# A change to a kernel

A Trainium2 kernel in raw Bass. Each change is traced through the code before it is run; then its result is given, and at the end why.

## The inputs

From the reference program:

~~~python
D_MODEL = 1024
BATCH = 1
SEQ = 1024
DEPTH = 1
SSM_EXPAND = 2
SSM_D_INNER = SSM_EXPAND * D_MODEL
SSM_HEAD_DIM = 64
SSM_HEADS = SSM_D_INNER // SSM_HEAD_DIM
SSM_GROUPS = 8
SSM_STATE = 128
SSM_CONV = 4
SSM_CHUNK = 256
SSM_XBC = SSM_D_INNER + 2 * SSM_GROUPS * SSM_STATE
SC_WIDTH = D_MODEL
SC_CONV = 3
D_IN_PROJ = SSM_D_INNER + SSM_XBC + SSM_HEADS + 4 * SC_WIDTH
SPLIT_Z = SSM_D_INNER
SPLIT_XBC = SPLIT_Z + SSM_XBC
SPLIT_DT = SPLIT_XBC + SSM_HEADS
SPLIT_SCB = SPLIT_DT + SC_WIDTH
SPLIT_SCC = SPLIT_SCB + SC_WIDTH
SPLIT_SCX = SPLIT_SCC + SC_WIDTH
N_BRANCH = 2
DN_ALPHA = (2 * DEPTH) ** 0.25
DN_BETA = (8 * DEPTH) ** -0.25
LN_EPS = 1e-5
RMS_EPS = 1e-5
DT_MIN = 1e-3
DT_MAX = 1e-1
kernel_name = "hybrid_ssd_shortconv_gated_merge"
_drawn_inputs = setup_inputs
def setup_inputs(seed: int = 0) -> dict:
    key = jax.random.key(seed)
    ks = jax.random.split(key, 20)
    f32 = jnp.float32
    nrm = lambda k, shape, sc: jax.random.normal(k, shape, f32) * sc
    u_dt = jax.random.uniform(ks[7], (DEPTH, SSM_HEADS), f32)
    dt0 = jnp.exp(u_dt * (math.log(DT_MAX) - math.log(DT_MIN)) + math.log(DT_MIN))
    dt_bias = dt0 + jnp.log(-jnp.expm1(-dt0))
    return {
        "x": nrm(ks[0], (BATCH, SEQ, D_MODEL), 1.0),
        "c": nrm(ks[1], (BATCH, D_MODEL), 1.0),
        "w_mod": nrm(ks[2], (DEPTH, D_MODEL, 3 * D_MODEL), 0.5 * D_MODEL ** -0.5),
        "b_mod": nrm(ks[3], (DEPTH, 3 * D_MODEL), 0.01),
        "w_in": nrm(ks[4], (DEPTH, D_MODEL, D_IN_PROJ), D_MODEL ** -0.5),
        "conv_ssm_w": nrm(ks[5], (DEPTH, SSM_CONV, SSM_XBC), SSM_CONV ** -0.5),
        "conv_ssm_b": nrm(ks[6], (DEPTH, SSM_XBC), 0.01),
        "dt_bias": dt_bias,
        "a_log": jnp.log(jax.random.uniform(ks[8], (DEPTH, SSM_HEADS), f32, 1.0, 16.0)),
        "d_skip": 1.0 + nrm(ks[9], (DEPTH, SSM_HEADS), 0.1),
        "ssm_norm_w": 1.0 + nrm(ks[10], (DEPTH, SSM_D_INNER), 0.1),
        "conv_sc_w": nrm(ks[11], (DEPTH, SC_CONV, SC_WIDTH), SC_CONV ** -0.5),
        "w_branch_a": nrm(ks[12], (DEPTH, SSM_D_INNER, D_MODEL), DN_BETA * SSM_D_INNER ** -0.5),
        "w_branch_b": nrm(ks[13], (DEPTH, SC_WIDTH, D_MODEL), DN_BETA * SC_WIDTH ** -0.5),
        "w_gate": nrm(ks[14], (DEPTH, D_MODEL, N_BRANCH * D_MODEL), D_MODEL ** -0.5),
        "b_gate": nrm(ks[15], (DEPTH, N_BRANCH * D_MODEL), 0.01),
        "w_out": nrm(ks[16], (DEPTH, D_MODEL, D_MODEL), DN_BETA * D_MODEL ** -0.5),
        "ln_g": 1.0 + nrm(ks[17], (DEPTH, D_MODEL), 0.1),
        "ln_b": nrm(ks[18], (DEPTH, D_MODEL), 0.01),
    }
def setup_inputs(seed=0):
    import zlib
    import numpy as np
    out = dict(_drawn_inputs(seed))
    spreads = {}
    factors = {'b_mod': 8.0,
     'conv_ssm_b': 8.0,
     'd_skip': 8.0,
     'ssm_norm_w': 6.386,
     'b_gate': 30.065,
     'ln_b': 5.848}
    for name, (base, spread) in spreads.items():
        noise = np.random.default_rng([zlib.crc32(name.encode()), seed]).standard_normal(out[name].shape)
        drawn = base * np.exp(spread * noise) if base else spread * noise
        out[name] = __import__('jax').numpy.asarray(drawn.astype(out[name].dtype))
    for name, factor in factors.items():
        out[name] = (out[name] * factor).astype(out[name].dtype)
    return out
~~~

## The kernel

This version passes the check below. Parts that the changes do not touch are left out, as marked.

~~~python
import concourse.bass as bass
from concourse import mybir
F32 = mybir.dt.float32
F32R = mybir.dt.float32r
ALU = mybir.AluOpType
ACT = mybir.ActivationFunctionType
P = 128
SEQ = 1024
D = 1024
KT = D // P
TT = SEQ // P
HALF = 512
INNER = 2 * D
GROUPS = 8
GW = INNER // GROUPS
HEADS = 32
HPG = HEADS // GROUPS
HD = 64
# ... lines 19 to 30 left out
SC_W = CONV_B + 32
B_MOD = SC_W + 24
B_GATE = B_MOD + 24
NORM_W = B_GATE + 16
C_VEC = NORM_W + 16
N_PAR = C_VEC + 8
U_C, U_C2, U_DT, U_B0 = 0, 32, 48, 49
# ... lines 38 to 85 left out
def build(nc, x, c, w_mod, b_mod, w_in, conv_ssm_w, conv_ssm_b, dt_bias, a_log, d_skip,
# ... lines 87 to 89 left out
    def place(name, shape, dt=F32, offset=None):
        size = 4
        for n in shape[1:]:
            size *= n
        size = (size + 31) // 32 * 32
        where = base[0] if offset is None else offset
        if offset is None:
            base[0] += size
        return nc.alloc_sbuf_tensor_at(name, shape, dt, offset=where)
    K = 1024
    u_base = base[0]
    u_hi = place("u_hi", [P, KT, SEQ], F32R)
    u_lo = place("u_lo", [P, KT, SEQ], F32R)
# ... lines 103 to 110 left out
    ones = place("ones", [P, P])
    par = place("par", [P, N_PAR])
# ... lines 113 to 121 left out
    shift = place("shift", [P, 8])
    scale1 = place("scale1", [P, 8])
    gate_col = place("gate_col", [P, 8])
    eps = place("eps", [P, 2])
# ... lines 126 to 131 stand in the diff
    dt_t = place("dt_t", [P, TT, HEADS])
    decay_in = place("decay_in", [P, TT, HEADS])
    to_end = place("to_end", [P, TT, HEADS])
    chunk_decay = place("chunk_decay", [P, TT, HEADS])
# ... lines 136 to 143 left out
        return place(name, shape, dt, offset=r0 + int(kb * K))
    xt = place("xt", [P, TT, D], F32, offset=a32)
    wm = in_r("wm", [P, KT, 2048], 0)
    uf = in_r("uf", [P, 2, HALF], 64)
    rows = in_r("rows", [P, 2, P], 68)
    alog_row = in_r("alog_row", [P, HEADS], 69)
    wg = place("wg", [P, KT, 1024], F32, offset=a32)
# ... lines 151 to 188 left out
    lng_b = in_r("lng_b", [P, D], 36)
    lnb_b = in_r("lnb_b", [P, D], 40)
# ... lines 191 to 194 left out
    xr = in_r("xr", [P, 2, D], 44)
    res = in_r("res", [P, D], 52)
    ob = in_r("ob", [P, 2, D], 56)
    wo0_hi = in_r("wo0_hi", [P, D], 68, F32R)
    wo0_lo = in_r("wo0_lo", [P, D], 72, F32R)
    wo_hi = place("wo_hi", [P, KT, D], F32R, offset=u_base)
    wo_lo = place("wo_lo", [P, KT, D], F32R, offset=u_base + 32 * K)
    wo = [(wo0_hi[:], wo0_lo[:])] + [(wo_hi[:, k, :], wo_lo[:, k, :]) for k in range(1, KT)]
    assert base[0] <= r0 and r0 + 76 * K <= nc.sbuf_usable_end, (base[0], r0)
    dense = [nc.alloc_psum_tensor(f"dense{k}", [P, 512], F32) for k in range(4)]
    tb = [nc.alloc_psum_tensor(f"tb{k}", [P, 512], F32) for k in range(2)]
    pb = nc.alloc_psum_tensor("pb", [P, 512], F32)
    yb = nc.alloc_psum_tensor("yb", [P, 512], F32)
    banks8 = dense + tb + [pb, yb]
    S = nc.alloc_semaphore
    x_in = [S("x_in0"), S("x_in1")]
    wm_in = [S(f"wm_in{k}") for k in range(4)]
    wg_in = S("wg_in")
    rows_in = S("rows_in")
    heads_in = S("heads_in")
# ... lines 215 to 223 left out
    p_filled, p_free = S("p_filled"), S("p_free")
    y_filled, y_free = S("y_filled"), S("y_free")
    consts = S("consts")
    par_ready = S("par_ready")
    ln_s = S("ln_steps")
    ln_sqrt = S("ln_sqrt")
    mod_filled = S("mod_filled")
    mod_s = S("mod_steps")
    uhi_s = S("u_hi_written")
    ulo_s = S("u_lo_written")
    sc_s = S("sc_steps")
    sc_tanh = S("sc_tanh")
    gslot_s = S("gate_slot_written")
# ... lines 237 to 242 stand in the diff
    conv_tanh = S("conv_tanh")
    yhi_s = S("y_hi_written")
    xw_s = S("x_weighted")
# ... lines 246 to 261 left out
    def x_fill(q):
        return q // 8 * 4 + q % 4, q // 4 % 2
# ... lines 264 to 269 left out
    def w_cols(w, col, width=P):
        v = at(col)
        cols = w[:, v.c:v.c + width] if v.k == 0 else w[:, bass.ds(nc.sync.snap(v.val()), width)]
        return cols.rearrange("(k p) f -> p k f", p=P)
# ... lines 274 to 289 left out
    wa, wb, wout = w_branch_a[0], w_branch_b[0], w_out[0]
    def units_b(g):
        if at(g).k == 0 and at(g).c == 0:
# ... lines 293 to 298 stand in the diff
            def load(n, src):
                n = at(n)
                wait(sp, lo_done, n + (-1))
# ... lines 302 to 315 left out
            for t in range(2):
                sp.dma_start(xt[:, 4 * t:4 * t + 4, :],
                             x[0, 512 * t:512 * (t + 1), :].rearrange("(t p) d -> p t d", p=P)
                             ).then_inc(x_in[t], 16)
            for dst, src in ((dtb_row, dt_bias), (alog_row, a_log), (d_row, d_skip)):
                sp.dma_start(dst[:], src.partition_broadcast(P).rearrange("p a d -> p (a d)")).then_inc(heads_in, 16)
            for k in (0, 2, 1, 3):
                sp.dma_start(wm[:, :, 512 * k:512 * (k + 1)],
                             w_cols(wmod, 512 * k, 512)).then_inc(wm_in[k], 16)
            def sc_units(b):
                for j, start in enumerate((SCC_COL, SCX_COL, SCG_COL, SCB_COL)):
                    load(b * 4 + U_C + j, w_cols(win, b * P + start))
                    if b.k == 0 and j == 3:
                        sp.wait_ge(filled, 16)
                        sp.dma_start(wg[:], w_cols(wmod, 2048, 1024)).then_inc(wg_in, 16)
            run(sp, sc_units, 0, 8, peel=1)
            def c2_units(f):
                for j in range(2):
                    load(f * 2 + U_C2 + 2 * j, w_cols(wgate, f * P + D + j * P))
# ... lines 335 to 337 left out
            load(U_DT, w_cols(win, DT_COL))
# ... lines 339 to 385 left out
        def _(act):
            nc_act = nc.scalar
            def split_hi(n, done):
                n = at(n)
                wait(act, w_in_s[n.mod(2)], (n.over(2) if n.k else Lin(n.c // 2)) * 16 + 16)
                wait(act, filled, done)
                nc_act.copy(w_hi[:, n.mod(4), :], raw[:, n.mod(2), :]).then_inc(hi_done, 1)
            act.wait_ge(t_filled, 1)
# ... lines 394 to 405 stand in the diff
                if q % 8 == 0:
                    act.wait_ge(mod_s, q // 4 + 2)
                if q >= 2:
                    act.wait_ge(ulo_s, q - 1)
                nc_act.activation(uf[:, q % 2, :], dense[q % 4][:], ACT.Identity, bias=shift[:, kt:kt + 1],
# ... lines 411 to 416 stand in the diff
                    if t == 0 and b.k == 0:
                        act.wait_ge(ulo_s, 16)
                    elif t == 0:
                        wait(act, sc_s, b * 6)
                    wait(act, filled, q + t + 1)
                    nc_act.copy(cv[:, HALF * t:HALF * (t + 1)],
                                dense[bank_of(q + t)][:]).then_inc(evac[bank_of(q + t)], 1)
                split_hi(n + 4, q + 2)
                split_hi(n + 5, q + 4)
                for t in range(2):
                    wait(act, filled, q + 4 + t + 1)
                    nc_act.activation(sg[:, HALF * t:HALF * (t + 1)], dense[bank_of(q + 4 + t)][:],
                                      ACT.Tanh, scale=0.5).then_inc(sc_tanh, 1)
                split_hi(n + 6, q + 6)
                split_hi(n + 7, q + 8)
# ... lines 432 to 438 left out
            def c2_pair(f):
                for j in range(2):
# ... lines 441 to 445 left out
                    for t in range(2):
# ... lines 447 to 450 left out
                        nc_act.activation(tgb[:, HALF * t:HALF * (t + 1)], dense[bank_of(q + t)][:],
                                          ACT.Tanh, scale=0.5, bias=gate_slot[:, j:j + 1]
                                          ).then_inc(evac[bank_of(q + t)], 1)
                    split_hi(n + 4, q + 2)
                    split_hi(n + 5, q + 4)
            run(act, c2_pair, 0, 8, step=2, peel=1)
            store_mb(Lin(7), 1)
            for t in range(2):
                act.wait_ge(filled, Q_DT + t + 1)
                nc_act.copy(dt_raw[:, HALF * t:HALF * (t + 1)],
                            dense[(Q_DT + t) % 4][0:32, :]).then_inc(evac[(Q_DT + t) % 4], 1)
            split_hi(U_DT + 4, Q_DT + 2)
            def dt_acts():
                act.wait_ge(dts, 1)
                nc_act.activation(dtv[2][:], dtv[1][:], ACT.Exp, scale=-1.0).then_inc(dta, 1)
                act.wait_ge(dts, 2)
                nc_act.activation(dtv[4][:], dtv[3][:], ACT.Ln).then_inc(dta, 1)
            def decay_acts():
                act.wait_ge(t_filled, 3)
                flat = "p c h -> p (c h)"
                nc_act.activation(decay_in[:].rearrange(flat), tb[0][:, 0:256], ACT.Exp).then_inc(dta, 1)
                nc_act.activation(to_end[:].rearrange(flat), tb[0][:, 256:512], ACT.Exp).then_inc(dta, 1)
                nc_act.copy(acum[:].rearrange(flat), tb[0][:, 0:256]).then_inc(t_free, 1)
                for k in range(2):
                    act.wait_ge(t_filled, 4 + k)
                    nc_act.copy(acum_t[:, HALF * k:HALF * (k + 1)], tb[(3 + k) % 2][0:32, :]).then_inc(t_free, 1)
                act.wait_ge(t_free, 5)
                act.dma_start(acum_dram, acum_t[:]).then_inc(acum_stored, 16)
                act.wait_ge(p_filled, 2)
                nc_act.activation(chunk_decay[:].rearrange(flat), pb[:, 0:256], ACT.Exp).then_inc(p_free, 1)
            def group(g):
# ... lines 482 to 498 left out
                def tanh(u):
                    src = (bf, cf, xf[0], xf[1])[u]
                    wait(act, conv_s, conv0 + (5 * u + 4))
                    nc_act.activation(th[:], src[:], ACT.Tanh).then_inc(conv_tanh, 1)
# ... lines 503 to 543 left out
                for k in range(6):
# ... lines 545 to 548 left out
                    nc_act.copy(dst, src).then_inc(t_free, 1)
# ... lines 550 to 560 left out
                def decay(ck):
# ... lines 562 to 564 left out
                    for h in range(HPG):
                        nc_act.activation(exp_s[:, ck % 2, h, :], acb[:, ck // 2 % 2, h, P * (ck % 2):P * (ck % 2 + 1)],
                                          ACT.Relu, scale=-1.0, bias=ac_g[:, ck, h:h + 1]).then_inc(exp_ready, 1)
# ... lines 568 to 592 left out
            def gate_tanh(f):
                q = Q_D + 2 * f if f else Q_D0
                for t in range(2):
# ... lines 596 to 598 left out
                    nc_act.activation(tga[:, f % 2, HALF * t:HALF * (t + 1)], dense[(q + t) % 4][:], ACT.Tanh,
                                      scale=0.5, bias=gate_half[:, f:f + 1]).then_inc(evac[(q + t) % 4], 1)
            gate_tanh(0)
            split_hi(U_D0 + 4, Q_TAIL)
            for k in range(4):
                t, j = k // 2, k % 2
                act.wait_ge(t_filled, T_TAIL + k + 1)
                nc_act.activation(y_hi[:, j, HALF * t:HALF * (t + 1)], tb[(T_TAIL + k) % 2][:], ACT.Copy,
                                  scale=par[:, NORM_W + 14 + j:NORM_W + 15 + j]).then_inc(yhi_s, 1)
            split_hi(U_TAIL + 4, Q_D + 2)
            split_hi(U_TAIL + 5, Q_D + 2)
            for f in range(KT):
                if f + 1 < KT:
                    gate_tanh(f + 1)
                if 1 <= f + 1 < 4:
                    split_hi(U_D + f + 5, Q_D + 2 * f + 4)
                if f == 2:
                    for b in range(2):
                        act.wait_ge(t_filled, T_TAIL + 5 + b)
                        nc_act.copy(gate_b[:, 512 * b:512 * (b + 1)], tb[(T_TAIL + b) % 2][:]).then_inc(gateb_s, 1)
                act.wait_ge(mix_s, 3 * f + 2)
                nc_act.copy(mix_hi[:, f, :], mt[:]).then_inc(mixhi_s, 1)
                if f == KT - 2:
                    act.wait_ge(w_in_s[U_E % 2], 16 * (U_E // 2 + 1))
                    nc_act.copy(wo[0][0], raw[:, U_E % 2, :]).then_inc(hi_done, 1)
            for k in range(1, KT):
# ... lines 625 to 627 left out
                nc_act.copy(wo[k][0], raw[:, n % 2, :]).then_inc(hi_done, 1)
            for t in range(TT):
                act.wait_ge(fin_s, FIN * t + 6)
                nc_act.activation(rstd_e[:], aggr_e[:, 1:2], ACT.Sqrt, bias=eps[:, 0:1]).then_inc(fin_sqrt, 1)
        @block.gpsimd
        def _(pool):
            g_ = nc.gpsimd
            g_.memset(ones[:], 1.0).then_inc(consts, 1)
            g_.memset(eps[:, 0:1], LN_EPS).then_inc(consts, 1)
            g_.memset(eps[:, 1:2], 4 * RMS_EPS).then_inc(consts, 1)
            pool.wait_ge(consts, 3)
            g_.affine_select(out=ident[:], in_=ones[:], compare_op=ALU.is_equal, fill=0.0, base=0,
                             pattern=[[-1, P]], channel_multiplier=1).then_inc(consts, 1)
            g_.affine_select(out=tri[:], in_=ones[:], compare_op=ALU.is_ge, fill=0.0, base=0,
                             pattern=[[1, P]], channel_multiplier=-1).then_inc(consts, 1)
            g_.affine_select(out=strict[:], in_=ones[:], compare_op=ALU.is_gt, fill=0.0, base=0,
                             pattern=[[-1, P]], channel_multiplier=1).then_inc(consts, 1)
            def split_lo(n, dst=None):
                n = at(n)
                wait(pool, hi_done, n + 1)
                hi = w_hi[:, n.mod(4), :] if dst is None else wo[dst][0]
                lo = w_lo[:, n.mod(4), :] if dst is None else wo[dst][1]
                g_.tensor_tensor(lo, raw[:, n.mod(2), :], hi, ALU.subtract).then_inc(lo_done, 1)
# ... lines 651 to 665 stand in the diff
            def group(g):
                first = g.k == 0
                n0, q0, _ = units_b(g)
                for j in range(4):
                    split_lo(n0 + 4 + j)
# ... lines 671 to 673 left out
                for ck in range(TT):
                    if not first and ck == 2:
                        split_lo(n0 + 8)
                        split_lo(n0 + 9)
# ... lines 678 to 680 left out
                    def weigh(dst, w, n=1):
                        g_.tensor_tensor(dst[:, ck % 2, :].rearrange("p (h d) -> p h d", h=HPG), x4,
# ... lines 683 to 690 left out
                split_lo(n0 + e)
                split_lo(n0 + e + 1)
            run(pool, group, 0, GROUPS, peel=1)
            for n in range(U_D0 + 4, U_E):
                split_lo(n)
            for k in range(KT):
                split_lo(U_E + k, dst=k)
        @block.vector
        def _(dve):
            v = nc.vector
            for t in range(2):
                dve.wait_ge(x_in[t], 16)
                for j in range(4):
# ... lines 704 to 724 stand in the diff
                v.tensor_tensor(shift[:, h], bank[:, 0:4], par[:, B_MOD + 4 * k:B_MOD + 4 * k + 4],
                                ALU.add).then_inc(mod_s, 1)
# ... lines 727 to 737 stand in the diff
                    dve.wait_ge(consts, 7)
                    dve.wait_ge(par_ready, 3)
                for t in range(2):
                    wait(dve, evac[bank_of(q + t)], use_of(q + t) + 1)
                    wait(dve, filled, q + 2 + t + 1)
                    v.tensor_tensor(prod[:, 2 + HALF * t:2 + HALF * (t + 1)], cv[:, HALF * t:HALF * (t + 1)],
# ... lines 744 to 747 left out
                for k in (1, 0):
                    wait(dve, sc_s, b * 6 + (2 - k))
                    v.scalar_tensor_tensor(out=cv[:], in0=prod[:, k:k + SEQ], scalar=col(sc_half, b + 8 * k),
                                           in1=cv[:], op0=ALU.mult, op1=ALU.add).then_inc(sc_s, 1)
                for t in range(2):
                    h = slice(HALF * t, HALF * (t + 1))
                    wait(dve, sc_tanh, b * 2 + (t + 1))
                    v.scalar_tensor_tensor(out=sg[:, h], in0=sg[:, h], scalar=1.0, in1=dense[bank_of(q + 4 + t)][:],
                                           op0=ALU.add, op1=ALU.mult).then_inc(evac[bank_of(q + 4 + t)], 1)
                for t in range(2):
                    h = slice(HALF * t, HALF * (t + 1))
# ... lines 759 to 765 left out
                v.tensor_tensor(cv[:], cv[:], sg[:], ALU.mult).then_inc(sc_s, 1)
                wait(dve, sc_s, b * 6 + 4)
                v.tensor_scalar(tile_of(hb_hi, b), cv[:], 1.0, None, ALU.mult).then_inc(sc_s, 1)
# ... lines 769 to 777 stand in the diff
                    q = f * 4 + Q_C2 + 4 * j
                    if f.k:
                        wait(dve, stored[j], (f.over(2)) * 16)
                    for t in range(2):
                        h = slice(HALF * t, HALF * (t + 1))
                        wait(dve, evac[bank_of(q + t)], use_of(q + t) + 1)
                        wait(dve, filled, q + 2 + t + 1)
                        v.scalar_tensor_tensor(out=mb[:, j, h], in0=tgb[:, h], scalar=1.0,
# ... lines 786 to 791 stand in the diff
                dve.wait_ge(heads_in, 48)
                v.tensor_tensor(dtv[0][:], tb[1][:, 0:256].rearrange("p (c h) -> p c h", c=TT), bc,
                                ALU.add).then_inc(t_free, 1)
# ... lines 795 to 797 left out
                dve.wait_ge(dta, 2)
                v.tensor_scalar(dtv[3][:], dtv[2][:], 1.0, None, ALU.add).then_inc(dts, 1)
                dve.wait_ge(dts, 2)
                v.tensor_scalar(dtv[5][:], dtv[3][:], -1.0, None, ALU.add).then_inc(dts, 1)
                dve.wait_ge(dts, 3)
                v.tensor_tensor(dtv[6][:], dtv[2][:], dtv[5][:], ALU.subtract).then_inc(dts, 1)
# ... lines 804 to 808 left out
                v.tensor_tensor(dtv[8][:], dtv[8][:], dtv[6][:], ALU.add).then_inc(dts, 1)
                dve.wait_ge(dts, 8)
                dve.wait_ge(dta, 3)
                v.tensor_tensor(dt_t[:], dtv[8][:], dtv[4][:], ALU.add).then_inc(dts, 1)
                dve.wait_ge(dts, 9)
                v.scalar_tensor_tensor(out=a_t[:], in0=dt_t[:], scalar=-1.0,
                                       in1=exp_a[:].unsqueeze(1).broadcast_to([P, TT, HEADS]),
                                       op0=ALU.mult, op1=ALU.mult).then_inc(dts, 1)
            def y_lo_part(g, t0, k):
                t, j = k // 2, k % 2
                h = slice(HALF * t, HALF * (t + 1))
                wait(dve, yhi_s, (g + (-1)) * 4 + (k + 1))
                v.scalar_tensor_tensor(out=y_lo[:, j, h], in0=tb[t_bank(t0 + k)][:], scalar=col(par, g * 2 + (NORM_W - 2 + j)),
                                       in1=y_hi[:, j, h], op0=ALU.mult, op1=ALU.subtract).then_inc(t_free, 1)
            def add_ya(q, s):
                t, f = s // 8, s % 8
                h = slice(HALF * t, HALF * (t + 1))
                wait(dve, filled, q + 1)
                v.tensor_tensor(ya[:, f, h], ya[:, f, h], dense[bank_of(q)][:],
                                ALU.add).then_inc(evac[bank_of(q)], 1)
            def group(g):
# ... lines 830 to 832 left out
                def group_params():
                    v.tensor_scalar(ac_g[:], heads_of(acum, slice(None), g), 1.0, None, ALU.mult).then_inc(gpar_s, 1)
                    v.tensor_scalar(dt_g[:], heads_of(dt_t, slice(None), g), 1.0, None, ALU.mult).then_inc(gpar_s, 1)
                    v.tensor_scalar(te_g[:], heads_of(to_end, slice(None), g), 1.0, None, ALU.mult).then_inc(gpar_s, 1)
                    v.tensor_scalar(d_g[:], col(d_row, g * HPG, HPG), 1.0, None, ALU.mult).then_inc(gpar_s, 1)
                if not first:
                    v.tensor_scalar(nw_g[:], col(par, g * 2 + (NORM_W - 2), 2), 1.0, None, ALU.mult).then_inc(nw_s, 1)
# ... lines 840 to 845 left out
                def taps(u):
# ... lines 847 to 851 left out
                    v.tensor_scalar(dst[:], cin[:, 3:3 + SEQ], col(conv_half, blk + 96), col(conv_half, blk + 128),
                                    ALU.mult, ALU.add).then_inc(conv_s, 1)
                    for k in (2, 1, 0):
                        wait(dve, conv_s, conv0 + (5 * u + 3 - k))
                        v.scalar_tensor_tensor(out=dst[:], in0=cin[:, k:k + SEQ], scalar=col(conv_half, blk + 32 * k),
                                               in1=dst[:], op0=ALU.mult, op1=ALU.add).then_inc(conv_s, 1)
                def silu(u):
                    dst = (bf, cf, xf[0], xf[1])[u]
                    wait(dve, conv_tanh, g * 4 + (u + 1))
                    v.scalar_tensor_tensor(out=dst[:], in0=th[:], scalar=1.0, in1=dst[:],
                                           op0=ALU.add, op1=ALU.mult).then_inc(conv_s, 1)
# ... lines 863 to 894 left out
                def combine(ck):
# ... lines 896 to 899 left out
                    add = dx[:, ck % 2, :]
                    if ck:
# ... lines 902 to 906 left out
                        v.tensor_tensor(yt[:], yt[:], dx[:, ck % 2, :], ALU.add).then_inc(comb_s, 1)
                        wait(dve, comb_s, k + 2)
                        add = yt[:]
                    v.tensor_tensor(yt[:], yb[:, GW:2 * GW], add, ALU.add).then_inc(y_free, 1)
# ... lines 911 to 916 left out
                for ck in range(TT):
                    k = (item + ck) * 3
                    last = ck == TT - 1
                    wait(dve, p_filled, item + (ck + P_B + 1))
                    wait(dve, ssd_s, k)
                    v.tensor_tensor(cbm[:], pb[:, 0:P], tri[:],
                                    ALU.mult).then_inc(p_free if last else ssd_s, 1)
                    wait(dve, exp_ready, (item + (ck + 1)) * 5)
                    wait(dve, y_filled, item + (ck - 1))
                    wait(dve, *((p_free, item + (ck + P_B + 1)) if last else (ssd_s, k + 1)))
                    v.tensor_tensor(m_t[:, ck % 2, :, :], exp_s[:, ck % 2, :, :],
                                    cbm[:].unsqueeze(1).broadcast_to([P, HPG, P]),
                                    ALU.mult).then_inc(ssd_s, 3 if last else 2 if ck == 0 else 1)
                    if ck:
                        wait(dve, y_filled, item + ck)
                    if ck == 0:
                        v.tensor_copy(state[:, 0, :], pb[:, GW:2 * GW]).then_inc(p_free, 1)
                    elif not last:
                        wait(dve, p_free, item + (ck + P_B))
# ... lines 936 to 940 left out
                        v.tensor_tensor(state[:, ck % 2, :], sdec[:], pb[:, GW:2 * GW], ALU.add).then_inc(p_free, 1)
# ... lines 942 to 945 left out
                    v.scalar_tensor_tensor(out=sz[:], in0=tz[:], scalar=1.0, in1=dense[bank_of(zq + ck)][:, 0:GW],
                                           op0=ALU.add, op1=ALU.mult).then_inc(evac[bank_of(zq + ck)], 1)
# ... lines 948 to 959 left out
            for k in range(KT):
                if k == 0:
                    dve.wait_ge(p_free, 1)
                v.tensor_scalar(diag[:, k, :], ident[:], gate_col[:, k:k + 1], 0.5, ALU.mult,
                                ALU.mult).then_inc(diag_s, 1)
            for f in range(KT):
# ... lines 966 to 977 left out
                v.tensor_tensor(mt[:], mt[:], mixb[:, f % 2, :], ALU.add).then_inc(mix_s, 1)
                dve.wait_ge(mixhi_s, f + 1)
                v.tensor_tensor(mix_lo[:, f, :], mt[:], mix_hi[:, f, :], ALU.subtract).then_inc(mix_s, 1)
            dve.wait_ge(gateb_s, 2)
            dve.wait_ge(lnp_in, 32)
            for t in range(TT):
# ... lines 984 to 987 left out
                for b in range(2):
                    h = slice(512 * b, 512 * (b + 1))
# ... lines 990 to 992 left out
                    v.scalar_tensor_tensor(out=res[:, h], in0=xr[:, t % 2, h], scalar=ALPHA, in1=res[:, h],
                                           op0=ALU.mult, op1=ALU.add).then_inc(fin_s, 1)
# ... lines 995 to 1001 left out
                v.scalar_tensor_tensor(out=ob[:, t % 2, :], in0=res[:], scalar=aggr_e[:, 0:1], in1=lng_b[:],
                                       op0=ALU.subtract, op1=ALU.mult).then_inc(fin_s, 1)
# ... lines 1004 to 1006 left out
                v.scalar_tensor_tensor(out=ob[:, t % 2, :], in0=ob[:, t % 2, :], scalar=rstd_e[:, 0:1],
                                       in1=lnb_b[:], op0=ALU.mult, op1=ALU.add).then_inc(fin_s, 1)
        @block.tensor
        def _(pe):
            mm = nc.tensor.matmul
            tr = nc.tensor.transpose
            def three(bank, s_hi, s_lo, m_hi, m_lo, start, stop):
                mm(bank, s_hi, m_hi, start=start, stop=False)
                mm(bank, s_hi, m_lo, start=False, stop=False)
                return mm(bank, s_lo, m_hi, start=False, stop=stop)
            def half_unit(n, q, t, a_hi=u_hi, a_lo=u_lo):
                n, q = at(n), at(q)
                s = n.mod(4)
                h = slice(HALF * t, HALF * (t + 1))
                if t == 0:
                    wait(pe, lo_done, n + 1)
                if n.k == 0 and n.c == U_C:
                    pe.wait_ge(ulo_s, (12, 16)[t])
                wait(pe, evac[bank_of(q)], use_of(q))
                for k in range(KT):
                    f = slice(P * k, P * (k + 1))
                    last = three(dense[bank_of(q)][:], w_hi[:, s, f], w_lo[:, s, f],
                                 a_hi[:, k, h], a_lo[:, k, h], k == 0, k == KT - 1)
                last.then_inc(filled, 1)
            pe.wait_ge(rows_in, 16 * 7)
            pe.wait_ge(consts, 4)
            tr(tb[0][:, 0:P], rows[:, 0, :], ident[:])
            tr(tb[0][:, P:N_PAR], rows[0:N_PAR - P, 1, :], ident[0:N_PAR - P, 0:N_PAR - P]).then_inc(t_filled, 1)
            pe.wait_ge(t_free, 1)
            for k2 in range(2):
# ... lines 1037 to 1043 stand in the diff
                                      ident[:])
# ... lines 1045 to 1056 stand in the diff
                for j in range(4):
# ... lines 1058 to 1070 stand in the diff
                    for t in range(2):
                        half_unit(n, q + t, t)
                    if j == 0 and f.k == 0:
                        pe.wait_ge(sc_s, 48)
# ... lines 1075 to 1080 stand in the diff
                t, j = k // 2, k % 2
                if k == 0:
                    wait(pe, yn_s, g * 9)
                wait(pe, t_free, t0 + (k - 1))
                for cc in range(4):
                    last = tr(tb[t_bank(t0 + k)][:, P * cc:P * (cc + 1)], y[:, 4 * t + cc, P * j:P * (j + 1)], ident[:])
                last.then_inc(t_filled, 1)
            def ya_fill(n, q, s):
                t, f = s // 8, s % 8
                h, fs = slice(HALF * t, HALF * (t + 1)), slice(P * f, P * (f + 1))
                wait(pe, evac[bank_of(q)], use_of(q))
                for j in range(2):
                    sl = (n + j).mod(4)
                    last = three(dense[bank_of(q)][:], w_hi[:, sl, fs], w_lo[:, sl, fs],
                                 y_hi[:, j, h], y_lo[:, j, h], j == 0, j == 1)
                last.then_inc(filled, 1)
            def group(g):
# ... lines 1098 to 1102 left out
                def to_tokens(k):
# ... lines 1104 to 1106 left out
                    for cc in range(4):
                        cs = slice(HALF * (k // 3) + P * cc, HALF * (k // 3) + P * (cc + 1))
                        last = tr(tb[t_bank(t0 + (k0 + k))][:, P * cc:P * (cc + 1)], src[:, cs], ident[:])
                    last.then_inc(t_filled, 1)
                halves(0, 0)
                if first:
                    for t in range(2):
                        pe.wait_ge(evac[(Q_DT + t) % 4], (Q_DT + t) // 4 + 1)
                    for ck in range(TT):
                        last = tr(tb[1][:, 32 * ck:32 * (ck + 1)], dt_raw[:, P * ck:P * (ck + 1)], ident[0:32, 0:32])
                    last.then_inc(t_filled, 1)
# ... lines 1118 to 1124 left out
                if first:
                    pe.wait_ge(dts, 10)
                    pe.wait_ge(p_free, 1)
                    at_ = a_t[:].rearrange("p c h -> p (c h)")
                    mm(tb[0][:, 0:256], tri[:], at_, start=True, stop=True)
                    mm(tb[0][:, 256:512], strict[:], at_, start=True, stop=True).then_inc(t_filled, 1)
                    mm(pb[:, 0:256], ones[:], at_, start=True, stop=True).then_inc(p_filled, 1)
                    for k in range(2):
                        pe.wait_ge(t_free, 2 + k)
                        for ck in range(4):
                            last = mm(tb[(3 + k) % 2][0:32, P * ck:P * (ck + 1)], a_t[:, 4 * k + ck, :], tri[:],
                                      start=True, stop=True)
                        last.then_inc(t_filled, 1)
# ... lines 1138 to 1159 left out
                def prep(ck):
# ... lines 1161 to 1163 left out
                    wait(pe, p_free, item + (ck + P_B))
                    last = mm(pb[:, 0:P], bf[:, cs], cf[:, cs], start=True, stop=True)
                    if ck < TT - 1:
# ... lines 1167 to 1169 left out
                        last = mm(pb[:, GW:2 * GW], bt[:, ck, :], x_end[:, ck % 2, :], start=True, stop=True)
                    last.then_inc(p_filled, 1)
                def main(ck):
# ... lines 1173 to 1175 left out
                    if ck:
                        wait(pe, p_free, item + (ck + P_B))
# ... lines 1178 to 1180 left out
                    for h in range(HPG):
                        last = mm(yb[:, GW + HD * h:GW + HD * (h + 1)], m_t[:, ck % 2, h, :],
                                  xdt[:, ck % 2, HD * h:HD * (h + 1)], start=True, stop=True)
                    last.then_inc(y_filled, 1)
                def z_tile(ck):
# ... lines 1186 to 1191 left out
                    for k in range(KT):
                        f = slice(P * k, P * (k + 1))
                        last = three(dense[bank_of(q)][:, 0:GW], u_hi[:, k, cs], u_lo[:, k, cs],
                                     w_hi[:, s:s + 2, f], w_lo[:, s:s + 2, f], k == 0, k == KT - 1)
                    last.then_inc(filled, 1)
# ... lines 1197 to 1211 left out
            for f in range(1, KT):
                for t in range(2):
                    half_unit(U_D + f, Q_D + 2 * f + t, t)
                if f == 1:
                    pe.wait_ge(diag_s, 8)
                    for k in range(KT):
                        bank = tb[(T_TAIL + k // 4) % 2]
                        last = mm(bank[:, P * (k % 4):P * (k % 4 + 1)], ones[:], diag[:, k, :], start=True, stop=True)
                        if k % 4 == 3:
                            last.then_inc(t_filled, 1)
# ... lines 1222 to 1224 left out
            pe.wait_ge(p_free, P_B + 64)
# ... lines 1226 to 1230 left out
            for k in range(KT):
                pe.wait_ge(mix_s, 3 * (k + 1))
                pe.wait_ge(lo_done, U_E + k + 1)
                for t in range(4):
                    for b in range(2):
                        last = out_tile(t, k, b)
                        if k == KT - 1:
                            last.then_inc(e_filled, 1)
            for t in range(4, TT):
                for b in range(2):
                    pe.wait_ge(e_evac, 2 * (t - 4) + b + 1)
                    for k in range(KT):
                        last = out_tile(t, k, b)
                    last.then_inc(e_filled, 1)
# ... lines 1245 to 1262 left out
~~~

## The check

Each version is built for the chip and then run in the instruction-level simulator with its race detector on. The run must end, and the outputs must be finite and agree with the reference within bounds. A version can fail by a data race, a semaphore race, a deadlock, NaN or inf, wrong values, a read of memory that it has not written, or a refusal by the build. The simulator fills memory that was never written with NaN and refuses most reads of bytes that still belong to an earlier tile.

## Change 1, to the kernel above

~~~diff
--- before.py
+++ after.py
@@ -126,6 +126,7 @@
     stats = place("stats", [P, 4, 2, 6])
     aggr = place("aggr", [P, 4, 2])
     rstd = place("rstd", [P, 4])
+    neg_mean = place("neg_mean", [P, 4])
     d_row = place("d_row", [P, HEADS])
     dtb_row = place("dtb_row", [P, HEADS])
     exp_a = place("exp_a", [P, HEADS])
@@ -237,6 +238,8 @@
     gpar_s = S("group_params")
     stored = [S("mb_stored0"), S("mb_stored1")]
     dts = S("dt_steps")
+    xn_s = S("x_normed")
+    wsum_s = S("weighted_row_steps")
     dta = S("dt_act_steps")
     ya_zero = S("ya_zeroed")
     conv_s = S("conv_steps")
@@ -293,6 +296,11 @@
             return Lin(U_B0), Lin(Q_B0), Lin(T_B0)
         g1 = at(g) + (-1)
         return g1 * 8 + U_B, g1 * 32 + Q_B, g1 * 10 + T_B
+    def u_lo_tile(engine, ops, q):
+        kt, t = x_fill(q)
+        h = slice(HALF * t, HALF * (t + 1))
+        engine.wait_ge(uhi_s, q + 1)
+        ops.tensor_tensor(u_lo[:, kt, h], uf[:, q % 2, :], u_hi[:, kt, h], ALU.subtract).then_inc(ulo_s, 1)
     with nc.Block() as block:
         @block.sync
         def _(sp):
@@ -394,12 +402,16 @@
             nc_act.copy(par[:], tb[0][:, 0:N_PAR]).then_inc(t_free, 1)
             act.wait_ge(consts, 6)
             for t in range(2):
-                act.wait_ge(ln_s, 17 * t + 12)
+                act.wait_ge(ln_s, 14 * t + 12)
                 nc_act.activation(rstd[:], aggr[:, :, 1], ACT.Sqrt, bias=eps[:, 0:1]).then_inc(ln_sqrt, 1)
-            for n in range(4):
-                split_hi(n, 0)
-            act.wait_ge(heads_in, 48)
-            nc_act.activation(exp_a[:], alog_row[:], ACT.Exp).then_inc(dta, 1)
+                act.wait_ge(ln_s, 14 * t + 14)
+                for j in range(4):
+                    xr_ = xt[:, 4 * t + j, :]
+                    nc_act.activation(xr_, xr_, ACT.Identity, bias=neg_mean[:, j:j + 1]).then_inc(xn_s, 1)
+                for j in range(4):
+                    xr_ = xt[:, 4 * t + j, :]
+                    act.wait_ge(xn_s, 8 * t + j + 1)
+                    nc_act.mul(xr_, xr_, rstd[:, j:j + 1]).then_inc(xn_s, 1)
             for q in range(16):
                 kt, t = x_fill(q)
                 act.wait_ge(filled, q + 1)
@@ -411,6 +423,12 @@
                                   scale=scale1[:, kt:kt + 1]).then_inc(evac[q % 4], 1)
                 act.wait_ge(evac[q % 4], q // 4 + 1)
                 nc_act.copy(u_hi[:, kt, HALF * t:HALF * (t + 1)], uf[:, q % 2, :]).then_inc(uhi_s, 1)
+                if q in (7, 11):
+                    split_hi(q // 4 - 1, 0)
+            for n in (2, 3):
+                split_hi(n, 0)
+            act.wait_ge(heads_in, 48)
+            nc_act.activation(exp_a[:], alog_row[:], ACT.Exp).then_inc(dta, 1)
             def sc_block(b):
                 n, q = b * 4 + U_C, b * 8 + Q_C
                 for t in range(2):
@@ -651,15 +669,17 @@
             def four(n):
                 for j in range(4):
                     split_lo(n + j)
+            for q in range(8):
+                u_lo_tile(pool, g_, q)
             for n in range(4):
                 split_lo(n)
             pool.wait_ge(ulo_s, 16)
             g_.memset(prod[:, 0:2], 0.0).then_inc(consts, 1)
             run(pool, four, 4, U_DT, step=4)
+            for n in range(U_DT, U_DT + 4):
+                split_lo(n)
             pool.wait_ge(p_filled, 1)
             g_.memset(ya[:], 0.0).then_inc(ya_zero, 1)
-            for n in range(U_DT, U_DT + 4):
-                split_lo(n)
             pool.wait_ge(filled, Q_DT)
             g_.memset(cin[:, 0:3], 0.0).then_inc(consts, 1)
             split_lo(U_DT + 4)
@@ -704,21 +724,31 @@
                     for k in range(2):
                         v.bn_stats(stats[:, j, k, :], xt[:, 4 * t + j, 512 * k:512 * (k + 1)]).then_inc(ln_s, 1)
                 if t:
-                    dve.wait_ge(ln_s, 17)
+                    dve.wait_ge(xn_s, 8)
                 for j in range(4):
-                    dve.wait_ge(ln_s, 17 * t + 8)
+                    dve.wait_ge(ln_s, 14 * t + 8)
                     v.bn_aggr(aggr[:, j, :], stats[:, j, :, :].rearrange("p a b -> p (a b)")).then_inc(ln_s, 1)
+                dve.wait_ge(ln_s, 14 * t + 12)
+                v.tensor_scalar(neg_mean[:], aggr[:, :, 0], -1.0, None, ALU.mult).then_inc(ln_s, 1)
                 dve.wait_ge(ln_sqrt, t + 1)
                 v.reciprocal(rstd[:], rstd[:]).then_inc(ln_s, 1)
-                dve.wait_ge(ln_s, 17 * t + 13)
-                for j in range(4):
-                    v.tensor_scalar(xt[:, 4 * t + j, :], xt[:, 4 * t + j, :], aggr[:, j, 0:1], rstd[:, j:j + 1],
-                                    ALU.subtract, ALU.mult).then_inc(ln_s, 1)
             dve.wait_ge(t_free, 1)
             v.tensor_scalar(conv_half[:], par[:, 0:160], 0.5, None, ALU.mult).then_inc(par_ready, 1)
             v.tensor_scalar(sc_half[:], par[:, SC_W:SC_W + 24], 0.5, None, ALU.mult).then_inc(par_ready, 1)
             v.tensor_scalar(gate_half[:], par[:, B_GATE:B_GATE + 16], 0.5, None, ALU.mult).then_inc(par_ready, 1)
-            for k in range(2):
+            def weighted_rows(w, cols, done):
+                acc = w[:, 0, cols]
+                v.tensor_scalar(acc, acc, par[:, C_VEC:C_VEC + 1], None, ALU.mult).then_inc(wsum_s, 1)
+                for k in range(1, KT):
+                    dve.wait_ge(wsum_s, done + k)
+                    v.scalar_tensor_tensor(out=acc, in0=w[:, k, cols], scalar=par[:, C_VEC + k:C_VEC + k + 1],
+                                           in1=acc, op0=ALU.mult, op1=ALU.add).then_inc(wsum_s, 1)
+            for i, k in enumerate((0, 2, 1, 3)):
+                dve.wait_ge(wm_in[k], 16)
+                weighted_rows(wm, slice(512 * k, 512 * (k + 1)), KT * i)
+                if i % 2 == 0:
+                    continue
+                k = i // 2
                 h = slice(4 * k, 4 * k + 4)
                 bank = (pb, yb)[k]
                 dve.wait_ge(mod_filled, k + 1)
@@ -727,11 +757,8 @@
                 v.scalar_tensor_tensor(out=scale1[:, h], in0=bank[:, 4:8], scalar=1.0,
                                        in1=par[:, B_MOD + 8 + 4 * k:B_MOD + 12 + 4 * k],
                                        op0=ALU.add, op1=ALU.add).then_inc(mod_s, 1)
-                for q in range(8 * k, 8 * k + 8):
-                    kt, t = x_fill(q)
-                    dve.wait_ge(uhi_s, q + 1)
-                    v.tensor_tensor(u_lo[:, kt, HALF * t:HALF * (t + 1)], uf[:, q % 2, :],
-                                    u_hi[:, kt, HALF * t:HALF * (t + 1)], ALU.subtract).then_inc(ulo_s, 1)
+            for q in range(8, 16):
+                u_lo_tile(dve, v, q)
             def sc_block(b):
                 q = b * 8 + Q_C
                 if b.k == 0:
@@ -769,9 +796,8 @@
                 wait(dve, sc_s, b * 6 + 5)
                 v.tensor_tensor(tile_of(hb_lo, b), cv[:], tile_of(hb_hi, b), ALU.subtract).then_inc(sc_s, 1)
             run(dve, sc_block, 0, 8, peel=1)
-            dve.wait_ge(p_filled, 1)
-            v.scalar_tensor_tensor(out=gate_col[:], in0=pb[:, 0:8], scalar=1.0, in1=par[:, B_MOD + 16:B_MOD + 24],
-                                   op0=ALU.mult, op1=ALU.add).then_inc(p_free, 1)
+            dve.wait_ge(wg_in, 16)
+            weighted_rows(wg, slice(0, D), 4 * KT)
             def c2_pair(f):
                 v.tensor_scalar(gate_slot[:], col(gate_half, f + 8, 2), 1.0, None, ALU.mult).then_inc(gslot_s, 1)
                 for j in range(2):
@@ -786,6 +812,8 @@
                                                in1=dense[bank_of(q + 2 + t)][:], op0=ALU.add,
                                                op1=ALU.mult).then_inc(evac[bank_of(q + 2 + t)], 1)
             run(dve, c2_pair, 0, 8, step=2, peel=1)
+            dve.wait_ge(p_filled, 1)
+            v.tensor_tensor(gate_col[:], pb[:, 0:8], par[:, B_MOD + 16:B_MOD + 24], ALU.add).then_inc(p_free, 1)
             def dt_steps():
                 bc = dtb_row[:].unsqueeze(1).broadcast_to([P, TT, HEADS])
                 dve.wait_ge(t_filled, 2)
@@ -1037,7 +1065,7 @@
                 def x_to_features(qs):
                     for q in qs:
                         kt, t = x_fill(q)
-                        pe.wait_ge(ln_s, 17 * (t + 1))
+                        pe.wait_ge(xn_s, 8 * (t + 1))
                         wait(pe, evac[q % 4], q // 4)
                         for j in range(4):
                             last = tr(dense[q % 4][:, P * j:P * (j + 1)], xt[:, 4 * t + j, P * kt:P * (kt + 1)],
@@ -1045,12 +1073,10 @@
                         last.then_inc(filled, 1)
                 if k2 == 0:
                     x_to_features(range(4))
+                pe.wait_ge(wsum_s, 2 * KT * (k2 + 1))
                 for j in range(8):
                     col0 = P * (4 * k2 + j % 4) + (j // 4) * D
-                    pe.wait_ge(wm_in[col0 // 512], 16)
-                    for k in range(KT):
-                        last = mm((pb, yb)[k2][:, j:j + 1], wm[:, k, col0:col0 + P],
-                                  par[:, C_VEC + k:C_VEC + k + 1], start=k == 0, stop=k == KT - 1)
+                    last = mm((pb, yb)[k2][:, j:j + 1], wm[:, 0, col0:col0 + P], ones[:, 0:1], start=True, stop=True)
                 last.then_inc(mod_filled, 1)
                 x_to_features(range(4, 8) if k2 == 0 else range(8, 16))
             def sc_block(b):
@@ -1058,13 +1084,6 @@
                     for t in range(2):
                         half_unit(b * 4 + U_C + j, b * 8 + (Q_C + 2 * j + t), t)
             run(pe, sc_block, 0, 8, peel=1)
-            pe.wait_ge(mod_s, 4)
-            pe.wait_ge(wg_in, 16)
-            for j in range(8):
-                for k in range(KT):
-                    last = mm(pb[:, j:j + 1], wg[:, k, P * j:P * (j + 1)],
-                              par[:, C_VEC + k:C_VEC + k + 1], start=k == 0, stop=k == KT - 1)
-            last.then_inc(p_filled, 1)
             def c2_pair(f):
                 for j in range(2):
                     n, q = f * 2 + (U_C2 + 2 * j), f * 4 + (Q_C2 + 4 * j)
@@ -1075,6 +1094,10 @@
                     for t in range(2):
                         half_unit(n + 1, q + 2 + t, t, hb_hi, hb_lo)
             run(pe, c2_pair, 0, 8, step=2, peel=1)
+            pe.wait_ge(wsum_s, 5 * KT)
+            for j in range(8):
+                last = mm(pb[:, j:j + 1], wg[:, 0, P * j:P * (j + 1)], ones[:, 0:1], start=True, stop=True)
+            last.then_inc(p_filled, 1)
             for t in range(2):
                 half_unit(U_DT, Q_DT + t, t)
             def y_transposes(g, t0, k):
~~~

### Trace

1. Hunks in order.
- `neg_mean` [P, 4] is added: 16 bytes, padded to 32.
- Semaphores `xn_s` and `wsum_s` are new.
- `u_lo_tile(engine, ops, q)` waits `uhi_s`, reads `uf[:, q % 2]` and `u_hi`, writes `u_lo`, and increments `ulo_s`.
- ACT takes over the x normalisation. `split_hi(0)` and `split_hi(1)` follow q = 7 and 11; `split_hi(2)`, `split_hi(3)` and the `exp_a` Exp follow the q loop.
- Pool takes `u_lo` tiles 0..7. `split_lo(U_DT..U_DT+3)` moves ahead of the `ya` memset.
- DVE computes `neg_mean`, drops its normalisation, sums the rows of `wm` and `wg`, and keeps `u_lo` tiles 8..15. `gate_col` moves after `c2_pair`.
- PE waits on `xn_s` and `wsum_s`, and multiplies summed rows by `ones[:, 0:1]`. The gate matmuls into `pb` move after `c2_pair`.

2. `ln_s` by hand. t=0: 8 `bn_stats` give 8, 4 `bn_aggr` give 12, `neg_mean` 13, `reciprocal` 14. t=1: 22, 26, 27, 28. The waits 14t+8, 14t+12 and 14t+14 match, and only DVE increments. Can `bn_stats` of t=1 overwrite `stats` before `bn_aggr` of t=0 has read it? DVE passed `wait_ge(ln_sqrt, 1)`, whose Sqrt waited `ln_s` 12, so the aggregates had finished.

3. Reuse of `aggr`, `neg_mean` and `rstd` in t=1. DVE waits `xn_s` 8 before the new `bn_aggr`, so all ACT biases and multiplies of t=0 are complete. ACT writes `rstd` again only after `ln_s` 26, which lies behind that wait. `xn_s` runs 1..4 (subtract), 5..8 (multiply), then 9..16. Each multiply waits `8*t+j+1`, the subtract of its own row, so the in-place read is ordered. PE waits `xn_s` 8 or 16 before transposing. The bias is a [P, 1] pointer, which ACTIVATE takes, and the multiply's scale has the same form.

4. `wsum_s` by hand. Each call gives 8 increments. The first call starts at 0 and waits 1..7; the calls for i=1, 2, 3 start at 8, 16, 24; the `wg` call starts at 32 and ends at 40. PE waits 16 for k2=0, after column blocks 0 and 2 (columns 0..511 and 1024..1535), exactly those of `col0`. For k2=1 it waits 32, and for the gate 40. The sum over k of w*c, then over partitions through `ones`, equals the old product. `par` is behind `t_free` 1; `ones` is behind PE's `consts` 4.

5. The removed PE waits. `wm_in` and `wg_in` are now awaited by DVE and reach PE through `wsum_s`. `mod_s` 4 protected `pb` from being overwritten before DVE read it; `wsum_s` 40 comes from DVE work that waits on mutual steps after PE has filled block 0, but does it cover the reads? DVE runs the whole `sc_block` before the `wg` sum, and those blocks depend on ACT tiles behind `wait_ge(mod_s, 4)`. Covered.

6. Could the moved gate deadlock? DVE finishes `c2_pair` before `p_filled` 1; PE finishes `c2_pair` before the gate. Pool no longer blocks on `p_filled` before units 48..51. ACT's last c2 pair gives `split_hi` up to 46+5=51. No cycle appears. At the start, load 2 needs `lo_done` 1, hence `split_hi(0)` after q=7 and Pool's tiles 0..7; neither needs load 2.

7. Now `ulo_s`, which has two incrementing engines: Pool for tiles 0..7 and DVE for 8..15. ACT guards the two-slot `uf` with `if q >= 2: act.wait_ge(ulo_s, q - 1)`. For q=2 the value 1 means tile 0, by Pool. For q=8 the value 7 means tiles 0..6; DVE's tile 8 cannot run yet, since it needs `uhi_s` 9. The count is sound up to here.

8. At q=9 the wait is `ulo_s >= 8`, meant to show that Pool tile 7 has finished reading `uf[:, 1]`. Which increments can be the eighth? Pool tile 7 needs only `uhi_s` 8. DVE tile 8 needs `uhi_s` 9, and ACT's q=8 work passes at `ulo_s` 7, so it needs no tile 7. After its copy ACT has given `uhi_s` 9, DVE may increment while Pool is still in tile 7. Then 7 + 1 = 8 opens the wait without tile 7, and ACT writes `uf[:, 1]` under Pool's read.

9. Does another line order tile 7 before tile 8? ACT at q=8 also waits `filled` 9 and `mod_s` 4. `mod_s` 4 comes from DVE after `mod_filled` 2, from PE after `wsum_s` 32 and x transposes 4..7, which need only evacuations of q 0..3. `filled` 9 needs `evac[0]` at 2, given by ACT's activation of q=4, which waited `ulo_s` 3. `split_hi(0)` at q=7 waits the weight DMA. Pool's tile 7 is in none of these. Both engines' increments are thus unordered at this wait.

10. The same count at q=10: value 9 can be tiles 0..6 plus 8 and 9, again without 7. PE's `ulo_s` wait of 12 for t=0 has the same weakness; 16 needs everything and is sound. The Trainium skill's GPSIMD reference puts a two-input Pool operation at about 2.6 cycles per element, roughly 1.1 µs for 512, and DVE is about twice as fast. ACT's two 512-element operations lie between, so tile 7 may well finish first in one run. The ordering is nevertheless timing only.

11. Remaining places. `exp_a` reads `alog_row` later than before, while Pool's `prod` memset waits only `ulo_s` 16; the address of `prod` is left out. Whether c2 buffers or `ya` share `wg`'s bytes is also left out, though the `ya` memset still waits `p_filled` 1. `xt` may be overwritten by `wg` only after `filled` 16, so all transposes are done. Operands on Pool are all in SBUF, and the subtract has the same form as `split_lo`.

12. Weighing. The counts of `ln_s`, `xn_s` and `wsum_s` hold, and no cycle was found. The fault is `ulo_s`: two engines increment it without mutual order, and ACT's q=9 wait for 8 can be met by either Pool tile 7 or DVE tile 8. The semaphore ambiguity precedes the overlap on `uf` that it would allow, so a semaphore race is the forecast, with a data race on `uf` slot 1 as the neighbouring possibility.

Verdict before the run: it fails with a semaphore race (chance of passing: 9 in 100).

### Result

The version failed with a semaphore race.

~~~text
SemaphoreRace: DVE (I-1845) increments semaphore 135:u_lo_written from 8 to 9 and is not ordered after Activation (I-517)'s wait for it >= 8, which can be met by Pool (I-1470) (incremented it to 8) and also by this update: on hardware the wait may pass after either.
~~~

## Trying a fix

Step 8 found this: the wait for 8 on `u_lo_written` can count DVE tile 8 instead of Pool tile 7; here Pool reached 8 and DVE 9. DVE's increments must follow Pool's eight. One wait before DVE's loop also mends step 10's counts of 9 and 12.

~~~diff
--- before.py
+++ after.py
@@ -758,4 +758,5 @@
                                        in1=par[:, B_MOD + 8 + 4 * k:B_MOD + 12 + 4 * k],
                                        op0=ALU.add, op1=ALU.add).then_inc(mod_s, 1)
+            dve.wait_ge(ulo_s, 8)
             for q in range(8, 16):
                 u_lo_tile(dve, v, q)
~~~

Every DVE increment now follows Pool's eighth, so each count names a fixed set of tiles. Pool's tiles need only `uhi_s` up to 8, and DVE gives both `mod_s` pairs before the new wait, so no cycle arises. No count or space changes. What remains is a hidden fault at an address left out: the later read of `alog_row`, or c2 buffers that share bytes with `wg`. A pass is more likely. Chance of passing: 81 in 100.

The patched version passed the check.

The pass confirms that the wait for 8 was the fault. The added wait cures it; `uf` slot 1 is no longer rewritten under tile 7 (not run on a chip). It gives up the overlap of DVE's tile 8 with Pool's tile 7. "also mends step 10's counts of 9 and 12" is false for 12: `half_unit` first waits `lo_done` 1, behind Pool's eight tiles. The forecast's address risks were guesses at left-out lines.

## Why change 1 failed

An increment that a wait did not count is safe when it is ordered after the wait, or after the increments that the wait counted. In the passing kernel DVE alone incremented `ulo_s`, in tile order, so a count named its tiles. A chip could be harmed: engines are ordered only by semaphores, so ACT could rewrite `uf[:, 1, :]` while a late Pool still reads it.

The trace in hindsight. The forecast was right, by the real cause. Steps 7 to 9 decided it: they found the wait and both possible increments, and ruled out `filled`, `mod_s` and `evac` as hidden orderings.

Step 10's "ACT's two 512-element operations lie between" undercounts: `split_hi(0, 0)`, a 1024-element copy, also follows q=7. Its claim that PE's wait for 12 "has the same weakness" is false: the `lo_done` 1 wait in front of it already puts Pool's tiles 0..7 behind PE, so 12 names DVE's tiles 8..11. Step 11's "waits only `ulo_s` 16" is incomplete: `split_lo(3)` ahead of the memset waits `hi_done` 4. That still does not cover the later Exp.

The open addresses in step 11 (`prod`, `ya`, the c2 buffers) rested on left-out lines. The patched version keeps those moves and passed the check.

To carry over. When a loop whose results are counted on one semaphore is split between two engines, take each wait on it and ask whether every increment that the wait does not count is ordered after the wait, or after the increments that it counts. If one is ordered after neither and can stand in for a counted one, as the second engine's first increment can here for the first engine's last, the count no longer names the finished tiles.
